# A change to a kernel

A Trainium2 kernel in raw Bass. Each change is traced through the code before it is run; then its result is given, and at the end why.

## The inputs

From the reference program:

~~~python
D_MODEL = 1024
BATCH = 1
SEQ = 256
DEPTH = 4
CHUNK = 64
N_MIXERS = 3
EPS = 1e-6
N_FOX = (DEPTH + 2) // 3
N_S5 = (DEPTH + 1) // 3
N_POOL = DEPTH // 3
FOX_HEADS = 16
FOX_HEAD_DIM = D_MODEL // FOX_HEADS
Q_BLOCK = 128
FOX_IN = 3 * D_MODEL + FOX_HEADS
FORGET_BIAS_CENTER = 3.0
S5_GROUP = 16
S5_GROUPS = D_MODEL // S5_GROUP
S5_STATE = 64
S5_DT_MIN = 1e-3
S5_DT_MAX = 1e-1
POOL_WINDOWS = (2, 4, 8, 16)
POOL_GROUPS = len(POOL_WINDOWS)
POOL_WIDTH = D_MODEL // POOL_GROUPS
D_FF = -(-8 * D_MODEL // (3 * 256)) * 256
F32 = jnp.float32
DEPTH_2 = 2
ROPE_BASE = 10000.0
LN_EPS = 1e-5
NEG = -1e30
RET_HEADS = 4
RET_DIM = 64
RET_W = RET_HEADS * RET_DIM
MLA_HEADS = 8
MLA_NOPE = 64
MLA_ROPE = 32
MLA_V = 64
MLA_Q_RANK = 256
MLA_KV_RANK = 128
MLA_W = MLA_HEADS * MLA_V
MLSTM_HEADS = 4
MLSTM_DIM = 64
MLSTM_W = MLSTM_HEADS * MLSTM_DIM
MLSTM_CONV = 4
MIX_W = RET_W + MLA_W + MLSTM_W
D_IN = sum(IN_SIZES)
D_FF_2 = 2816
N_EXPERTS = 8
TOP_K = 2
D_FF_EXPERT = 3584
def setup_inputs(seed=0):
    out = dict(first_inputs(seed))
    for name, value in second_inputs(seed + 1).items():
        if name != "x":
            out[name + "_2"] = value
    return out
def setup_inputs(seed=0):
    import zlib
    import numpy as np
    out = dict(_drawn_inputs(seed))
    spreads = {}
    factors = {'s5_a_re': 62.792,
     'pool_b': 7.781,
     'ret_gn_w_2': 28.514,
     'mla_q_norm_w_2': 8.0,
     'mla_kv_norm_w_2': 8.0,
     'mlstm_conv_b_2': 8.0,
     'mlstm_b_i_2': 8.0,
     'mlstm_gn_w_2': 8.0,
     'ln1_w_2': 3.332,
     'ln1_b_2': 3.355,
     'ln2_w_2': 3.801,
     'ln2_b_2': 3.406}
    for name, (base, spread) in spreads.items():
        noise = np.random.default_rng([zlib.crc32(name.encode()), seed]).standard_normal(out[name].shape)
        drawn = base * np.exp(spread * noise) if base else spread * noise
        out[name] = jnp.asarray(drawn.astype(out[name].dtype))
    for name, factor in factors.items():
        out[name] = (out[name] * factor).astype(out[name].dtype)
    return out
~~~

## The kernel

This version passes the check below. Parts that the changes do not touch are left out, as marked.

~~~python
from contextlib import ExitStack
import numpy as np
import concourse.bass as bass
from concourse import mybir
P = 128
S = 256
TT = S // P
D = 1024
KD = D // P
DEPTH1 = 4
N_HEADS = 16
HD = 64
D_FF = 2816
# ... lines 14 to 25 left out
NEG = -1e30
RING = 3
PROB_X = 23552
SLOT = 6144
FC = 256
NSUB = FC // P
CAP = 88
EW = 896
ET = EW // P
ET_A = 4
# ... lines 36 to 41 stand in the diff
ALU = mybir.AluOpType
ACT = mybir.ActivationFunctionType
F32 = mybir.dt.float32
BF16 = mybir.dt.bfloat16
# ... lines 46 to 49 left out
def constant_table():
# ... lines 51 to 56 left out
    chunk = np.where(q < (k // 64 + 1) * 64, 0.0, NEG)
    late["mla_mask"] = np.concatenate([chunk, np.zeros((P, P)), chunk], 1)
    up = np.where(q >= k, 0.0, NEG)
# ... lines 60 to 107 left out
    at, out, n = {}, [], 0
    for part in (early, late):
# ... lines 110 to 132 left out
        self.count = {}
# ... lines 134 to 140 left out
    def up(self, name, n=1):
        self.count[name] = self.count.get(name, 0) + n
        return self.value(name)
# ... lines 144 to 146 left out
        reg, adds, before, rounds = self.loops.pop()
# ... lines 148 to 159 left out
def build(nc, inp, table, out):
# ... lines 161 to 163 left out
    with ctx:
        def sb(name, shape, dt=F32):
            return ctx.enter_context(nc.sbuf_tensor(name, shape, dt))
        def sem(name):
            return ctx.enter_context(nc.semaphore(name))
        ring = sb("ring", [P, RING, SLOT])
# ... lines 170 to 177 left out
        arena = sb("arena", [P, ARENA])
# ... lines 179 to 181 left out
        r_diag = sb("norm_scale_diagonal", [P, TT, P])
        r_cols = sb("norm_scale_columns", [P, S])
        heads_b = sb("heads_b", [P, 16])
        ps = ctx.enter_context(nc.psum_tensor("ps", [P, 8, 512], F32))
        def cst(name, p=P, lo=0, n=None):
            a, width = const_at[name]
            if a >= n_early:
                a += LATE_AT - n_early
                return arena[0:p, a + lo:a + (width if n is None else lo + n)]
            return const[0:p, a + lo:a + (width if n is None else lo + n)]
# ... lines 192 to 217 left out
        v_rows = cv(TT, D)
# ... lines 219 to 221 left out
        cv = Carve()
        cv(TT, D)
        silu = cv(2, NSUB * S)
        hid = cv(2, NSUB * S)
# ... lines 226 to 237 stand in the diff
        v_g = cv(8, GPT, CK, C5)
        k_all = cv(8, CK, C5)
        uT = cv(8, S)
        b_zip = cv(C5 + G5 * 2 * C5)
        cv.at = 25616
        s5p = cv(12, G5)
        a_re, a_im, dt5, mag, phi_hi, phi_lo, k_re, k_im, t0, t1, t2, t3 = (s5p[:, i, :] for i in range(12))
# ... lines 245 to 273 left out
        rowv = arena[:, 15360:17408].rearrange("p (a n) -> p a n", a=2)
# ... lines 275 to 321 left out
        loaded = [sem(f"slot_loaded{i}") for i in range(RING)]
        released = [sem(f"slot_released{i}") for i in range(RING)]
# ... lines 324 to 328 left out
        x_part = sem("x_quarters_ready")
        z_ready = sem("normalised_rows_ready")
        norm_loaded = sem("norm_vectors_loaded")
        gate_scaled = sem("gate_scaled")
        t_ready = sem("weight_sums_ready")
# ... lines 334 to 340 stand in the diff
        full_dve = sem("psum_full_for_dve")
        drained_act = sem("act_drained_psum")
        drained_dve = sem("dve_drained_psum")
        act_to_dve = sem("act_result_for_dve")
        dve_to_act = sem("dve_result_for_act")
        dve_to_pe = sem("dve_result_for_pe")
        act_step = sem("act_step_done")
        dve_step = sem("dve_step_done")
        gate_full = sem("gate_full")
        up_full = sem("up_full")
        silu_ready = sem("silu_ready")
        hid_ready = sem("hidden_ready")
# ... lines 353 to 369 left out
        rows_loaded = sem("row_vectors_loaded")
# ... lines 371 to 378 left out
        MAGIC = 1.5 * 2.0 ** 23
        PI = 3.1415925
        TWO_PI_HI, TWO_PI_LO = 6.28125, 2 * np.pi - 6.28125
        block = ctx.enter_context(nc.Block())
# ... lines 383 to 390 stand in the diff
            use = [0]
            sp.dma_start(x[:, :, :], inp["x"][0].rearrange("(t p) d -> p t d", p=P)).then_inc(x_loaded, 16)
            sp.dma_start(const[:, :], table[:, 0:n_early]).then_inc(const_loaded, 16)
            def slot_free():
                slot = use[0] % RING
                use[0] += 1
                if use[0] > RING:
                    sp.wait_ge(released[slot], t.up(f"released{slot}"))
                return slot
            def piece(w, c0, n, kt=KD):
                slot = slot_free()
                dst = ring[:, slot, 0:kt * n].rearrange("p (k n) -> p k n", n=n)
                src = w.rearrange("(k p) n -> p k n", p=P)[:, :, c0:c0 + n]
                cuts = [0, (kt + 2) // 3, (2 * kt + 2) // 3, kt] if kt > 2 else None
                if cuts:
                    for a, b in zip(cuts, cuts[1:]):
                        sp.dma_start(dst[:, a:b], src[:, a:b]).then_inc(loaded[slot], 16)
                else:
                    third = n // 4
                    for a, b in ((0, third), (third, 2 * third), (2 * third, n)):
                        sp.dma_start(dst[:, :, a:b], src[:, :, a:b]).then_inc(loaded[slot], 16)
            def chunk(gate, up, down, f0):
                slot = slot_free()
                for i, w in enumerate((gate, up)):
                    sp.dma_start(ring[:, slot, i * 2048:(i + 1) * 2048].rearrange("p (k n) -> p k n", n=FC),
                                 w.rearrange("(k p) n -> p k n", p=P)[:, :, bass.ds(f0, FC)]).then_inc(loaded[slot], 16)
                sp.dma_start(ring[:, slot, 4096:6144].rearrange("p (s n) -> p s n", n=D),
                             down[bass.ds(f0, FC), :].rearrange("(s p) n -> p s n", p=P)).then_inc(loaded[slot], 16)
            def ffn(key):
# ... lines 420 to 425 stand in the diff
                piece(w, 2048, 512)
                for c0 in (0, D, 512, D + 512):
                    piece(w, c0, 512)
                for c0 in (0, 512):
                    piece(inp["fox_w_out"][j], c0, 512)
            def s5():
                piece(inp["s5_w_in"][0], 0, 512)
                piece(inp["s5_w_in"][0], 512, 512)
                sp.wait_ge(taps_done, 1)
                for c0 in (0, D, 512, D + 512):
                    piece(inp["s5_w_glu"][0], c0, 512)
            def pool():
                piece(inp["pool_w"][0].rearrange("g c d -> (g c) d"), 0, S)
# ... lines 439 to 449 stand in the diff
                    piece(w, c0, n)
                piece(inp["mla_w_uq_2"][l], 0, 768, kt=2)
                piece(inp["mla_w_ukv_2"][l], 0, D, kt=1)
# ... lines 453 to 459 stand in the diff
                    for slot in PIECE_SLOTS[j]:
                        sp.wait_ge(released[slot], t.count[f"released{slot}"] + 1)
                else:
                    sp.wait_ge(z_ready, 4 * TT)
            def expert_stretch(gate, up, down, f0, first):
                def place(j):
                    if first:
                        place_free(j)
                    else:
                        sp.wait_ge(ex_released[j], t.up(f"ex_released{j}"))
# ... lines 470 to 479 left out
                sp.dma_start(pieces[5][:, 0:2 * D].rearrange("p (s n) -> p s n", n=D),
                             down[bass.ds(f0 + ET_A * P, 2 * P), :].rearrange("(p s) n -> p s n", s=2)).then_inc(ex_loaded[5], 16)
                sp.dma_start(pieces[5][:, 2 * D:3 * D], down[bass.ds(f0 + (ET - 1) * P, P), :]).then_inc(ex_loaded[5], 16)
            def moe_pass(b):
                for e in range(N_EXP):
                    gate, up, down = (inp[k][0, e] for k in ("moe_w_gate_2", "moe_w_up_2", "moe_w_down_2"))
                    done = 0
                    if b == e == 0:
                        expert_stretch(gate, up, down, 0, True)
                        done = 1
# ... lines 490 to 494 left out
            sp.wait_ge(overflow_ready, 1)
# ... lines 496 to 503 left out
        def _(act):
# ... lines 505 to 525 left out
            def then(ins):
                ins.then_inc(act_step, 1)
                act.wait_ge(act_step, t.up("act_step"))
            def drain(ins):
                ins.then_inc(drained_act, 1)
                return t.up("drained_act")
            def full():
                act.wait_ge(full_act, t.up("full_act"))
# ... lines 534 to 548 left out
            def ffn(beside=None, fast=True):
                for c in range(N_CH):
                    par = t.count.get("gate_full", 0) % 2
                    t.up("gate_full")
                    act.wait_ge(gate_scaled, t.up("gate_scaled"))
                    g = gu[:, par, 0, :] if fast else silu[:, par, :]
                    act.activation(g, g, ACT.Silu).then_inc(silu_ready, 1)
                    if beside:
                        beside(c)
# ... lines 558 to 688 left out
            def turned_z(base, w, b, l):
                for j in (0, 2):
# ... lines 691 to 695 left out
                    last = drain(ins)
                return last
            def hybrid(l):
# ... lines 699 to 766 left out
                for c in range(4):
                    name, dst = ("ret_gn_w_2", c) if c < 2 else ("mlstm_gn_w_2", 4 + c)
# ... lines 769 to 866 left out
        def _(pe):
            t = Tally()
            use = [0]
            holder = {}
            def take():
                slot = use[0] % RING
                use[0] += 1
                pe.wait_ge(loaded[slot], t.up(f"loaded{slot}", 48))
                return slot
            def claim(*banks):
                for b in banks:
                    if b in holder:
                        pe.wait_ge(*holder.pop(b))
            def to_act(ins, *banks):
                ins.then_inc(full_act, 1)
                tk = (drained_act, t.up("drained_act"))
# ... lines 883 to 885 left out
            def to_dve(ins, *banks):
                ins.then_inc(full_dve, 1)
                tk = (drained_dve, t.up("drained_dve"))
                for b in banks:
                    holder[b] = tk
                return tk
            done_with = []
            def release(slot):
                done_with.append(slot)
            def carry(ins):
                if done_with:
                    ins.then_inc(released[done_with.pop()], 1)
                return ins
            def to_x(ins, part, bank):
                ins.then_inc(full_dve, 1)
                holder[bank] = (x_part, 4 * t.count["ver"] - 7 + part)
# ... lines 902 to 938 left out
            def xT_ready(tks):
                for tk in tks[2:]:
                    pe.wait_ge(*tk)
# ... lines 942 to 954 left out
            def scale_cols(b):
                pe.wait_ge(dve_to_pe, t.up("dve_to_pe"))
                claim(b)
                return to_dve(pe.matmul(ps[:, b, 0:S], lhsT=cst("ones"), rhs=r_diag[:, :, :].rearrange("p i n -> p (i n)"),
                                        start=True, stop=True), b)
            def turn_z(base):
                tks = []
                for i in range(TT):
                    pe.wait_ge(z_ready, t.up("z_ready"))
                    for j in range(4):
                        claim(base + j)
                        for kk in range(2):
                            k = 2 * j + kk
                            ins = pe.transpose(ps[:, base + j, (kk * TT + i) * P:(kk * TT + i + 1) * P],
                                               x[:, i, k * P:(k + 1) * P], ident)
                            if k == i == 0:
                                carry(ins)
# ... lines 972 to 978 stand in the diff
                h_par = h_of(t.count["hid_ready"] % 2)
                w = ring[:, slot, 4096:6144].rearrange("p (s n) -> p s n", n=D)
                def one(s, i, h):
                    return pe.matmul(ps[:, 4 + 2 * i + h, :], lhsT=h_par[:, s * S + i * P:s * S + (i + 1) * P],
                                     rhs=w[:, s, h * 512:(h + 1) * 512], start=(c == s == 0),
                                     stop=(c == N_CH - 1 and s == NSUB - 1), skip_group_check=True)
                if c < N_CH - 1:
                    for s in range(NSUB):
                        for i in range(TT):
                            for h in range(2):
                                ins = one(s, i, h)
                    ins.then_inc(released[slot], 1)
                    return
                t.up("ver")
                for h in range(2):
# ... lines 994 to 1003 stand in the diff
                slots = []
                for c in range(N_CH + 1):
                    if c < N_CH:
                        if c >= 4:
                            pe.wait_ge(turned_kept, c - 3)
                        par = (t.up("chunk") - 1) % 2
                        slot = take()
                        slots.append(slot)
                        claim(2 * par, 2 * par + 1)
                        for half, full in ((0, gate_full), (1, up_full)):
                            w = ring[:, slot, half * 2048:(half + 1) * 2048].rearrange("p (k n) -> p k n", n=FC)
                            for s in range(NSUB):
                                ins = feats(ps[:, 2 * par + half, s * S:(s + 1) * S], w, s * P, P, xT,
                                            waits=waits if c == half == s == 0 else ())
                            ins.then_inc(full, 1)
                        if c == 0:
                            scale_cols(4)
                    if c >= 1:
                        pe.wait_ge(hid_ready, t.count["hid_ready"] + 1)
# ... lines 1023 to 1081 stand in the diff
                    slot, w = wslot(512)
                    for i in range(TT):
                        b = 2 * c + i
                        claim(b)
                        to_x(rows(ps[:, b, :], mixT, i, w, 0, 512, waits=waits if b == 0 else ()), b, b)
                    release(slot)
            def fox(j):
# ... lines 1089 to 1091 left out
                to_dve(feats(ps[0:16, 7, 0:S], w, 512, 16, xT, waits=[(0, waits[1]), (4, waits[3])]), 7)
# ... lines 1093 to 1195 left out
            def s5():
                waits = raw_xT((0, 1, 2, 3))
                for c in range(2):
                    slot, w = wslot(512)
                    for m in range(4):
# ... lines 1201 to 1207 left out
                        if m % 2 == 1:
                            tk = to_dve(ins, b)
# ... lines 1210 to 1213 left out
                for j in range(GPT):
# ... lines 1215 to 1222 left out
                    if j % 2:
                        tk = (to_act, to_dve)[j // 2 % 2](ins, j // 2)
# ... lines 1225 to 1293 left out
            def pool():
# ... lines 1295 to 1298 left out
                for j in range(4):
                    claim(j)
                    mix = cst(f"pool{WINDOWS[j]}")
                    for kk in range(2):
                        k = 2 * j + kk
                        o = ps[:, j, kk * S:(kk + 1) * S]
                        ins = pe.matmul(o, lhsT=xn[:, 0, k * P:(k + 1) * P], rhs=mix[:, 0:S], start=True, stop=False,
                                        skip_group_check=True)
# ... lines 1307 to 1325 left out
            def attend(pairs, scores, v_of, ahead=None, behind=None, bank=lambda h: 6 + h % 2, of_pair=None):
                pt = {}
                for i in range(pairs + 3):
# ... lines 1329 to 1344 left out
                    if i >= 3:
# ... lines 1346 to 1356 left out
                        old_tk, tk = (tk if h else None), to_dve(ins, b)
# ... lines 1358 to 1378 left out
            def hybrid(l, waits):
# ... lines 1380 to 1532 left out
                slots = [wslot(512) for _ in range(2)]
# ... lines 1534 to 1564 left out
            def moe_pass(nth):
# ... lines 1566 to 1590 left out
                def sweep(j, kh, b0, frees, full):
# ... lines 1592 to 1594 left out
                    for f in range(ET):
                        w_f = w_pairs[:, :, f // 2, f % 2] if f < ET - 1 else w[:, :, f * P:(f + 1) * P]
                        bank, c0 = b0 + f // ET_A, f % ET_A * CAP
# ... lines 1598 to 1605 left out
                def down(j, s0, n, frees):
                    pe.wait_ge(ex_loaded[j], t.up(f"ex_loaded{j}", EX_LOADS[j]))
                    pe.wait_ge(hid_ready, t.up("hid_ready"))
                    w = pieces[j].rearrange("p (s n) -> p s n", n=D)
                    for m in range(KD):
                        o = ps[:, 4 + m // 4, (m % 4) * CAP:(m % 4 + 1) * CAP]
                        for s in range(n):
                            for h in HALVES:
                                ins = pe.matmul(o[h], lhsT=w[:, s, m * P + h.start:m * P + h.stop],
                                                rhs=hid_e[:, (s0 + s) * CAP:(s0 + s + 1) * CAP], start=False, stop=False,
                                                skip_group_check=True)
                                if m == s == h.start == 0:
                                    ins.then_inc(ex_released[frees], 1)
                    return ins
# ... lines 1620 to 1633 left out
                with pe.Fori(0, N_EXP) as e:
# ... lines 1635 to 1640 left out
                    for b in (4, 5):
                        pe.matmul(ps[:, b, :], lhsT=zeros[0:1, 0:P], rhs=zeros[0:1, :], start=True, stop=False,
                                  skip_group_check=True)
# ... lines 1644 to 1688 left out
            pe.matmul(pos, lhsT=cst("before"), rhs=sel.rearrange("p i e -> p (i e)"), start=True, stop=False,
                      skip_group_check=True)
# ... lines 1691 to 1699 left out
        def _(dve):
            t = Tally()
            def then(ins):
                ins.then_inc(dve_step, 1)
                dve.wait_ge(dve_step, t.up("dve_step"))
# ... lines 1705 to 1707 left out
            def signal(which, n=1):
                signal_op().then_inc(which, n)
            def drain(ins):
                ins.then_inc(drained_dve, 1)
                return t.up("drained_dve")
            def full():
                dve.wait_ge(full_dve, t.up("full_dve"))
            def raw_xT(g, banks, sums=True):
                for j, b in enumerate(banks):
# ... lines 1717 to 1721 left out
                    if sums and j == 1:
                        dve.wait_ge(drained_dve, t.value("drained_dve"))
                        token_sums(early=True)
                if sums:
                    dve.wait_ge(drained_dve, t.value("drained_dve"))
                    token_sums(early=False)
            def token_sums(early):
                (a11, a12), (a21, a22) = xA
                tt = dve.tensor_tensor
                if early:
                    tt(S3, a11, a21, ALU.subtract).then_inc(s_ready, 1)
                    t.up("s_ready")
                    return
                for o, a, b, op in ((S1, a21, a22, ALU.add), (S2, S1, a11, ALU.subtract), (S4, a12, S2, ALU.subtract)):
                    tt(o, a, b, op).then_inc(s_ready, 1)
                    dve.wait_ge(s_ready, t.up("s_ready"))
            def weight_sums(c, nth):
                use = FAST_USE[nth] + c
                slot, par = use % RING, (N_CH * (nth + 1) + c) % 2
                dve.wait_ge(loaded[slot], 48 * (use // RING + 1))
                (b11, b12), (b21, b22) = blocks(slot)
                t3, t2, t4 = (t_sum[:, par, i] for i in range(3))
                tt = dve.tensor_tensor
                then(tt(t3, b22, b12, ALU.subtract))
                then(tt(b12, b12, b11, ALU.subtract))
# ... lines 1747 to 1752 stand in the diff
                for i in range(TT):
                    ins = dve.tensor_scalar(r_diag[:, i, :], ident, small[:, 6 + i:7 + i], None, ALU.mult)
                ins.then_inc(dve_to_pe, 1)
            def scale_cols(b):
                full()
                dve.wait_ge(drained_dve, drain(dve.tensor_copy(r_cols[:, :], ps[:, b, 0:S])))
# ... lines 1759 to 1769 left out
            def add_x(o, src, alpha):
                if alpha is None:
                    return dve.tensor_tensor(o, o, src, ALU.add)
                return dve.scalar_tensor_tensor(out=o, in0=o, scalar=alpha, in1=src, op0=ALU.mult, op1=ALU.add)
# ... lines 1774 to 1776 left out
            def add_down(alpha):
                for h in range(2):
                    for i in range(TT):
                        full()
                        ins = add_x(x[:, i, h * 512:(h + 1) * 512], ps[:, 4 + 2 * i + h, :], alpha)
                        if alpha is None:
                            ins.then_inc(x_part, 1)
                        else:
                            normalise(ins, i, h)
            def ffn_plain(beside):
                scale_cols(4)
                for c in range(N_CH):
                    par = t.count.get("up_full", 0) % 2
                    dve.wait_ge(gate_full, t.count.get("up_full", 0) + 1)
                    dve.tensor_tensor(two(silu[:, par, :]), two(ps[:, 2 * par, :]), r_two, ALU.mult).then_inc(gate_scaled, 1)
                    dve.wait_ge(up_full, t.up("up_full"))
                    then(dve.tensor_tensor(two(hid[:, par, :]), two(ps[:, 2 * par + 1, :]), r_two, ALU.mult))
                    dve.wait_ge(silu_ready, t.up("silu_ready"))
                    dve.tensor_tensor(hid[:, par, :], silu[:, par, :], hid[:, par, :], ALU.mult).then_inc(hid_ready, 1)
# ... lines 1796 to 1802 stand in the diff
                u2, u3, u4 = (u_sum[:, i] for i in range(3))
# ... lines 1804 to 1809 stand in the diff
                        weight_sums(1, nth)
                    dve.wait_ge(gate_full, t.count.get("up_full", 0) + 1)
                    then(dve.tensor_copy(u2, prod(bA, 0)))
                    tt(out(0, 0), u2, prod(bD, 0), ALU.add)
                    then(tt(u2, u2, prod(bA, 1), ALU.add))
                    dve.wait_ge(mid_full, t.up("mid_full"))
                    tt(u3, u2, prod(bB, 0), ALU.add)
                    then(tt(u4, u2, prod(bB, 1), ALU.add))
                    tt(out(1, 1), u3, prod(bB, 1), ALU.add)
                    dve.wait_ge(up_full, t.up("up_full"))
# ... lines 1820 to 1839 stand in the diff
                        full()
                        ins = add_x(x[:, i, c * 512:(c + 1) * 512], ps[:, banks[2 * c + i], :], alpha)
                        if alpha is None:
                            ins.then_inc(x_part, 1)
                        else:
                            normalise(ins, i, c)
            def fox(j):
# ... lines 1847 to 1852 left out
                dve.wait_ge(drained_dve, drain(ins))
# ... lines 1854 to 1867 left out
                then(dve.tensor_tensor_scan(negC[0:16, :], cst("ones", 16, 0, 1).to_broadcast([16, S]), f_buf[0:16, 3, :],
                                            0.0, ALU.mult, ALU.add))
                dve.tensor_copy(negC[HD:HD + 16, :], negC[0:16, :]).then_inc(dve_to_pe, 1)
                if j == 0:
                    s5_signs()
                def project(i):
# ... lines 1874 to 1876 left out
                    drain(dve.tensor_tensor(kT[:, i, :], ps[:, 7, S:2 * S], r_cols[:, :], ALU.mult))
# ... lines 1878 to 2021 left out
            def s5():
# ... lines 2023 to 2096 left out
                for c in range(2):
                    for i in range(TT):
                        full()
                        dve.wait_ge(act_to_dve, t.up("act_to_dve"))
                        b = 4 * c + i
                        tt = dve.tensor_tensor
                        dve.wait_ge(drained_dve, drain(tt(glu[:, 2 * c + i, :], glu[:, 2 * c + i, :], ps[:, b, :], ALU.mult)))
                        xs = x[:, i, c * 512:(c + 1) * 512]
# ... lines 2105 to 2120 stand in the diff
                    dve.wait_ge(act_to_dve, t.up("act_to_dve"))
                    then(dve.reciprocal(small[:, 6 + i:7 + i], small[:, 4 + i:5 + i]))
                    dve.tensor_scalar(xn[:, i, :], x[:, i, :], small[:, 6 + i:7 + i], None, ALU.mult).then_inc(dve_to_pe, 1)
                for i in range(TT):
                    ins = dve.tensor_tensor(x[:, i, :], x[:, i, :], rowv[:, 0, :], ALU.add)
# ... lines 2126 to 2132 left out
                dve.wait_ge(drained_dve, t.value("drained_dve"))
                weight_sums(0, 1)
                mix_out(banks=(4, 5, 6, 7))
            dve.memset(zeros[:, :], 0.0).then_inc(hid_ready, 1)
# ... lines 2137 to 2143 left out
            dve.wait_ge(drained_dve, drain(dve.tensor_copy(vec[:, 0:VEC_TOTAL], ps[:, 7, 0:VEC_TOTAL])))
# ... lines 2145 to 2160 left out
            def normalise(ins, i, h):
                dve.wait_ge(drained_dve, drain(ins))
                then(dve.bn_stats(small[:, 36 + 12 * i + 6 * h:42 + 12 * i + 6 * h], x[:, i, h * 512:(h + 1) * 512]))
                if h:
                    dve.bn_aggr(small[:, 60 + 2 * i:62 + 2 * i], small[:, 36 + 12 * i:48 + 12 * i]).then_inc(dve_to_act, 1)
                    dve.wait_ge(act_to_dve, t.up("act_to_dve"))
                    then(dve.reciprocal(small[:, 6 + i:7 + i], small[:, 4 + i:5 + i]))
                    dve.tensor_scalar(x[:, i, :], x[:, i, :], small[:, 60 + 2 * i:61 + 2 * i], small[:, 6 + i:7 + i],
                                      ALU.subtract, ALU.mult).then_inc(z_ready, 1)
# ... lines 2170 to 2193 left out
                def then(ins):
                    ins.then_inc(late_step, 1)
                    dve.wait_ge(late_step, t.up("late_step"))
# ... lines 2197 to 2246 left out
                then(dve.tensor_tensor_scan(g[:, 3, :], cst("ones", 4, 0, 1).to_broadcast([4, S]), g[:, 7, :], 0.0,
                                            ALU.mult, ALU.add))
# ... lines 2249 to 2415 left out
            lg, mx, ixf, oh1, oh2, sel, gate, posm, wgt, dif = (route[:, i] for i in range(10))
# ... lines 2417 to 2455 left out
~~~

## The check

Each version is built for the chip and then run in the instruction-level simulator with its race detector on. The run must end, and the outputs must be finite and agree with the reference within bounds. A version can fail by a data race, a semaphore race, a deadlock, NaN or inf, wrong values, a read of memory that it has not written, or a refusal by the build. The simulator fills memory that was never written with NaN and refuses most reads of bytes that still belong to an earlier tile.

## Change 1, to the kernel above

~~~diff
--- before.py
+++ after.py
@@ -36,6 +36,11 @@
 ET_B = ET - ET_A
 NCK, CK = 32, 8
 ARENA = 26384
+N_CH = D_FF // FC
+DOWN_LOADS = [range(1)] + [range(a, a + 2) for a in range(1, N_CH, 2)]
+FFN_USE = N_CH + len(DOWN_LOADS)
+HID_SLOT = FFN_USE - 3
+POOL_USE = 8 + N_CH + 6 + FFN_USE
 LATE_AT = 17408
 HALVES = (slice(0, 64), slice(64, 128))
 PASSES = -(-S // CAP)
@@ -226,12 +231,22 @@
         gu = arena[:, cv.at - 4 * NSUB * S:cv.at].rearrange("p (a u n) -> p a u n", a=2, u=2)
         t_sum = cv(2, 3 * 2 * 4 * P).rearrange("p a (t u k n) -> p a t u k n", t=3, u=2, k=4)
         u_sum = cv(3, 2 * P).rearrange("p a (u n) -> p a u n", u=2)
+        t_flat = t_sum.rearrange("p a t u k n -> p a t (u k n)")
+        h_sum = arena[:, 11008:11008 + 3 * N_CH * P].rearrange("p (t c n) -> p t c n", t=3, n=P)
         s_sum = arena[:, 13312:15360].rearrange("p (a k n) -> p a k n", a=4, k=4)
         S1, S2, S3, S4 = (s_sum[:, i] for i in range(4))
         xA = [[xT[:, 4 * h:4 * h + 4, i * P:(i + 1) * P] for h in range(2)] for i in range(TT)]
         def blocks(slot):
             w = ring[:, slot, 0:4096].rearrange("p (u k n) -> p u k n", u=2, n=FC)
             return [[w[:, :, 4 * h:4 * h + 4, f * P:(f + 1) * P] for f in range(2)] for h in range(2)]
+        def kept(use0, c, n=1):
+            at = 4096 + c % 4 * NSUB * S
+            return ring[:, (use0 + HID_SLOT + c // 4) % RING, at:at + n * NSUB * S]
+        def down_blocks(slot, n):
+            w = ring[:, slot, 0:n * NSUB * D].rearrange("p (q s n) -> p q s n", q=n, s=NSUB)
+            return [[w[:, :, s, h * 512:(h + 1) * 512] for h in range(2)] for s in range(2)]
+        def down_sums_at(par, n):
+            return (t_flat[:, par, i, 0:512 * n].rearrange("p (q n) -> p q n", n=512) for i in range(3))
         cv = Carve()
         cv(2 * TT * D)
         wT = cv(8, GPT, P)
@@ -334,7 +349,13 @@
         s_ready = sem("token_sums_ready")
         mid_full = sem("middle_products_full")
         prods_read = sem("products_read")
-        FAST_USE = [25, 37, 56, 76]
+        FAST_USE = [8 + N_CH + 6]
+        for between in (1, 8, 9):
+            FAST_USE.append(FAST_USE[-1] + FFN_USE + between)
+        down_full = sem("down_products_full")
+        down_read = sem("down_products_read")
+        sums_used = sem("down_weight_sums_used")
+        h_ready = sem("hidden_sums_ready")
         def x_at(ver):
             return (x_part, 4 * (ver - 1)) if 2 <= ver <= 9 else (x_ready, 1 if ver == 1 else ver - 8)
         full_act = sem("psum_full_for_act")
@@ -383,8 +404,6 @@
         gu1 = inp["ffn_w_gate_up"]
         FFNS = {("a", i): (gu1[i, :, 0:D_FF], gu1[i, :, D_FF:2 * D_FF], inp["ffn_w_down"][i]) for i in range(DEPTH1)}
         FFNS["b"] = (inp["ffn_w_gate_2"][0], inp["ffn_w_up_2"][0], inp["ffn_w_down_2"][0])
-        N_CH = D_FF // FC
-        POOL_USE = 8 + N_CH + 6 + N_CH
         @block.sync
         def _(sp):
             t = Tally()
@@ -420,6 +439,21 @@
                 gate, up, down = FFNS[key]
                 for c in range(N_CH):
                     chunk(gate, up, down, c * FC)
+            def ffn_two(key):
+                gate, up, down = FFNS[key]
+                for c in range(N_CH):
+                    slot = slot_free()
+                    dst = ring[:, slot, 0:4096].rearrange("p (u k n) -> p u k n", u=2, n=FC)
+                    g, u = (w.rearrange("(k p) n -> p k n", p=P)[:, :, c * FC:(c + 1) * FC] for w in (gate, up))
+                    sp.dma_start(dst[:, 0], g).then_inc(loaded[slot], 16)
+                    for k in (0, 4):
+                        sp.dma_start(dst[:, 1, k:k + 4], u[:, k:k + 4]).then_inc(loaded[slot], 16)
+                for cs in DOWN_LOADS:
+                    slot, n = slot_free(), NSUB * len(cs)
+                    dst = ring[:, slot, 0:n * D].rearrange("p (s n) -> p s n", n=D)
+                    w = down[cs[0] * FC:(cs[0] + len(cs)) * FC, :].rearrange("(s p) n -> p s n", p=P)
+                    for a, b, lo, hi in ((0, n // 2, 0, D), (n // 2, n, 0, 512), (n // 2, n, 512, D)):
+                        sp.dma_start(dst[:, a:b, lo:hi], w[:, a:b, lo:hi]).then_inc(loaded[slot], 16)
             def fox(j):
                 w = inp["fox_w_in"][j]
                 piece(w, 2560, 528)
@@ -439,11 +473,11 @@
             fox(0)
             ffn(("a", 0))
             s5()
-            ffn(("a", 1))
+            ffn_two(("a", 1))
             pool()
-            ffn(("a", 2))
+            ffn_two(("a", 2))
             fox(1)
-            ffn(("a", 3))
+            ffn_two(("a", 3))
             def hybrid(l):
                 w = inp["w_in_2"][l]
                 for c0, n in ((0, 512), (512, 512), (1440, 512), (1952, 520), (1024, 416)):
@@ -453,7 +487,7 @@
                 for c0 in (0, 512):
                     piece(inp["w_out_2"][l], c0, 512)
             hybrid(0)
-            ffn("b")
+            ffn_two("b")
             hybrid(1)
             def place_free(j):
                 if j < N_PIECES - 1:
@@ -972,7 +1006,7 @@
                         if i == TT - 1:
                             tks.append((2 * j, (to_act if j % 2 == 0 else to_dve)(ins, base + j)))
                 return tks
-            def down(c, slot, h_of, plain=True):
+            def down(c, slot, h_of):
                 if c == 0:
                     claim(4, 5, 6, 7)
                 pe.wait_ge(hid_ready, t.up("hid_ready"))
@@ -994,10 +1028,7 @@
                     for i in range(TT):
                         for s in range(NSUB):
                             ins = one(s, i, h)
-                        if plain:
-                            to_x(ins, 2 * h + i, 4 + 2 * i + h)
-                        else:
-                            to_dve(ins, 4 + 2 * i + h)
+                        to_x(ins, 2 * h + i, 4 + 2 * i + h)
                 release(slot)
             def ffn_plain(tks, beside):
                 waits = [(0, tks[1]), (4, tks[3])]
@@ -1023,59 +1054,99 @@
                         beside(c)
                         down(c - 1, slots[c - 1], lambda par: hid[:, par, :])
             def ffn(w11, w12, w22, banks=(0, 2, 1, 3), plain=True):
-                bA, bB, bD, bC = banks
                 turn0 = t.count.get("s_ready", 0)
                 t.up("s_ready", 4)
-                slots = []
-                for c in range(N_CH + 1):
-                    if c < N_CH:
-                        par = (t.up("chunk") - 1) % 2
-                        n = t.up("fast") - 1
-                        slot = take()
-                        slots.append(slot)
-                        if c == 0:
-                            for tk in w11:
-                                pe.wait_ge(*tk)
-                        else:
-                            pe.wait_ge(prods_read, n)
-                        (b11, b12), (b21, b22) = blocks(slot)
-                        t3, t2, t4 = (t_sum[:, par, i] for i in range(3))
-                        (a11, a12), (a21, a22) = xA
-                        def product(bank, at, x_of, w_of):
-                            if c == 0 and at == 0:
-                                claim(bank)
-                            for u in range(2):
-                                o = ps[:, bank, at + u * P:at + (u + 1) * P]
-                                for k in range(4):
-                                    for h in HALVES:
-                                        ins = pe.matmul(o[h], lhsT=w_of[:, u, k, h], rhs=x_of[:, k, :], start=(k == 0),
-                                                        stop=(k == 3))
-                                        carry(ins)
-                            return ins
-                        product(bA, 0, a11, b11)
-                        for tk in w12 if c == 0 else ():
+                use0 = use[0]
+                fast0 = t.count.get("fast", 0)
+                sums0 = t.count.get("t_ready", 0)
+                hid0 = t.count["hid_ready"]
+                (a11, a12), (a21, a22) = xA
+                for c in range(N_CH):
+                    par = (t.up("chunk") - 1) % 2
+                    t.up("fast")
+                    slot = take()
+                    bA, bB, bD, bC = banks if c % 2 == 0 else (4, 5, 6, 7)
+                    if c == 0:
+                        for tk in w11:
                             pe.wait_ge(*tk)
-                        product(bD, 0, a12, b21)
-                        pe.wait_ge(t_ready, n + 1)
-                        if c == 0:
-                            pe.wait_ge(s_ready, turn0 + 1)
-                        product(bB, 0, S3, t3)
-                        for tk in w22 if c == 0 else ():
-                            pe.wait_ge(*tk)
-                        product(bC, 0, a22, t4)
-                        if c == 0:
-                            pe.wait_ge(s_ready, turn0 + 3)
-                        product(bA, 2 * P, S2, t2).then_inc(gate_full, 1)
-                        product(bB, 2 * P, S1, b12).then_inc(mid_full, 1)
-                        if c == 0:
-                            pe.wait_ge(s_ready, turn0 + 4)
-                        product(bC, 2 * P, S4, b22).then_inc(up_full, 1)
-                        if c == 0 and plain:
-                            scale_cols(4)
-                    if c >= 1:
-                        down(c - 1, slots[c - 1], lambda par: gu[:, par, 0, :], plain)
-                for b in banks:
-                    holder[b] = (prods_read, t.count["fast"])
+                    elif c >= 2:
+                        pe.wait_ge(prods_read, fast0 + c - 1)
+                    (b11, b12), (b21, b22) = blocks(slot)
+                    t3, t2, t4 = (t_sum[:, par, i] for i in range(3))
+                    def product(bank, at, x_of, w_of):
+                        if c < 2 and at == 0:
+                            claim(bank)
+                        for u in range(2):
+                            o = ps[:, bank, at + u * P:at + (u + 1) * P]
+                            for k in range(4):
+                                for h in HALVES:
+                                    ins = pe.matmul(o[h], lhsT=w_of[:, u, k, h], rhs=x_of[:, k, :], start=(k == 0),
+                                                    stop=(k == 3))
+                                    carry(ins)
+                        return ins
+                    product(bA, 0, a11, b11)
+                    for tk in w12 if c == 0 else ():
+                        pe.wait_ge(*tk)
+                    product(bD, 0, a12, b21)
+                    pe.wait_ge(t_ready, sums0 + c + 1)
+                    if c == 0:
+                        pe.wait_ge(s_ready, turn0 + 1)
+                    product(bB, 0, S3, t3)
+                    for tk in w22 if c == 0 else ():
+                        pe.wait_ge(*tk)
+                    product(bC, 0, a22, t4)
+                    if c == 0:
+                        pe.wait_ge(s_ready, turn0 + 3)
+                    product(bA, 2 * P, S2, t2).then_inc(gate_full, 1)
+                    product(bB, 2 * P, S1, b12).then_inc(mid_full, 1)
+                    if c == 0:
+                        pe.wait_ge(s_ready, turn0 + 4)
+                    product(bC, 2 * P, S4, b22).then_inc(up_full, 1)
+                    release(slot)
+                    if c == 0 and plain:
+                        pe.wait_ge(dve_to_pe, t.up("dve_to_pe"))
+                        to_dve(pe.matmul(ps[:, bD, S:2 * S], lhsT=cst("ones"),
+                                         rhs=r_diag[:, :, :].rearrange("p i n -> p (i n)"), start=True, stop=True))
+                order = ((3, 5), (4, 4), (5, 6), (1, 0), (2, 1), (6, 2), (7, 3))
+                drained0 = t.count["drained_dve"]
+                last_order = ((1, 0), (2, 1), (6, 2), (7, 3), (4, 4), (3, 5), (5, 6))
+                for n, cs in enumerate(DOWN_LOADS):
+                    last = n == len(DOWN_LOADS) - 1
+                    slot = take()
+                    (b11, b12), (b21, b22) = down_blocks(slot, len(cs))
+                    t3, t2, t4 = down_sums_at((t.count["chunk"] + N_CH + n) % 2, len(cs))
+                    pe.wait_ge(hid_ready, hid0 + cs[-1] + 1)
+                    pe.wait_ge(h_ready, t.count.get("h_ready", 0) + cs[-1] // 4 + 1)
+                    pe.wait_ge(t_ready, sums0 + N_CH + n + 1)
+                    if n == 0:
+                        pe.wait_ge(prods_read, fast0 + N_CH - 1)
+                    for which, bank in last_order if last else order:
+                        if n == 0 and bank == 0:
+                            pe.wait_ge(prods_read, fast0 + N_CH)
+                        for q, c in enumerate(cs):
+                            h = kept(use0, c).rearrange("p (f i n) -> p f i n", f=2, i=2)
+                            lhs, rhs = {1: (h[:, 0, 0], b11), 2: (h[:, 1, 0], b21), 3: (h_sum[:, 2, c], b22),
+                                        4: (h[:, 1, 1], t4), 5: (h_sum[:, 0, c], b12), 6: (h_sum[:, 1, c], t2),
+                                        7: (h[:, 0, 1], t3)}[which]
+                            ins = carry(pe.matmul(ps[:, bank, :], lhsT=lhs, rhs=rhs[:, q, :], start=(n == 0),
+                                                  stop=(last and q == len(cs) - 1), skip_group_check=True))
+                        if last:
+                            ins.then_inc(down_full, 1)
+                            if which in (2, 4, 5):
+                                part = {2: 0, 4: 1, 5: 3}[which]
+                                holder[bank] = (x_part, 4 * t.count["ver"] - 3 + part) if plain else (drained_dve, drained0 + part + 1)
+                            else:
+                                holder[bank] = (down_read, t.up("down_read"))
+                    release(slot)
+                    if not last:
+                        ins.then_inc(sums_used, 1)
+                t.up("h_ready", 3)
+                t.up("t_ready", FFN_USE)
+                t.up("hid_ready", N_CH)
+                t.up("ver")
+                if not plain:
+                    t.up("drained_dve", 4)
+                holder[7] = (prods_read, t.count["fast"])
             def mix_out(waits):
                 t.up("ver")
                 for c in range(2):
@@ -1747,6 +1818,30 @@
                 then(tt(t2, b22, b12, ALU.subtract))
                 ins = tt(t4, b21, t2, ALU.subtract)
                 ins.then_inc(t_ready, 1)
+            def down_sums(n, nth):
+                use, cs = FAST_USE[nth] + N_CH + n, DOWN_LOADS[n]
+                slot = use % RING
+                dve.wait_ge(loaded[slot], 48 * (use // RING + 1))
+                if n >= 2:
+                    dve.wait_ge(sums_used, t.count.get("sums_used", 0) + n - 1)
+                (b11, b12), (b21, b22) = down_blocks(slot, len(cs))
+                t3, t2, t4 = down_sums_at((N_CH * (nth + 1) + 9 + n) % 2, len(cs))
+                tt = dve.tensor_tensor
+                then(tt(t3, b22, b12, ALU.subtract))
+                then(tt(b12, b12, b11, ALU.subtract))
+                then(tt(t2, b22, b12, ALU.subtract))
+                tt(t4, b21, t2, ALU.subtract).then_inc(t_ready, 1)
+            def hidden_sums(g, nth):
+                n = min(4, N_CH - 4 * g)
+                dve.wait_ge(hid_ready, 1 + N_CH * (nth + 1) + 4 * g + n)
+                h = kept(FAST_USE[nth], 4 * g, n).rearrange("p (c f i n) -> p c f i n", c=n, f=2, i=2)
+                h11, h12, h21, h22 = h[:, :, 0, 0], h[:, :, 1, 0], h[:, :, 0, 1], h[:, :, 1, 1]
+                s1, s2, s4 = (h_sum[:, i, 4 * g:4 * g + n] for i in range(3))
+                tt = dve.tensor_tensor
+                then(tt(s1, h21, h22, ALU.add))
+                tt(h21, h11, h21, ALU.subtract)
+                then(tt(s2, s1, h11, ALU.subtract))
+                tt(s4, h12, s2, ALU.subtract).then_inc(h_ready, 1)
             def scale_diag():
                 dve.wait_ge(act_to_dve, t.up("act_to_dve"))
                 then(dve.reciprocal(small[:, 6:8], small[:, 4:6]))
@@ -1796,7 +1891,6 @@
                     beside(c)
                 add_down(None)
             def ffn(nth, alpha=None, beside=None, banks=(0, 2, 1, 3)):
-                bA, bB, bD, bC = banks
                 tt = dve.tensor_tensor
                 def prod(bank, n):
                     return ps[:, bank, 2 * P * n:2 * P * (n + 1)].rearrange("p (u n) -> p u n", u=2)
@@ -1804,6 +1898,7 @@
                 for c in range(N_CH):
                     par = t.count.get("up_full", 0) % 2
                     g, u = gu[:, par, 0, :], gu[:, par, 1, :]
+                    bA, bB, bD, bC = banks if c % 2 == 0 else (4, 5, 6, 7)
                     def out(f, i):
                         return gu[:, par, :, f * S + i * P:f * S + (i + 1) * P]
                     if c == 0:
@@ -1820,20 +1915,62 @@
                     tt(out(1, 0), u4, prod(bC, 1), ALU.add)
                     tt(out(0, 1), u3, prod(bC, 0), ALU.add).then_inc(prods_read, 1)
                     dve.wait_ge(prods_read, t.up("prods_read"))
-                    if 0 < c < N_CH - 1:
-                        weight_sums(c + 1, nth)
+                    if c + 2 < N_CH:
+                        weight_sums(c + 2, nth)
+                    else:
+                        down_sums(c + 2 - N_CH, nth)
                     if alpha is None:
                         if c == 0:
-                            scale_cols(4)
+                            full()
+                            dve.wait_ge(drained_dve, drain(dve.tensor_copy(r_cols[:, :], ps[:, bD, S:2 * S])))
                         tt(two(g), two(g), r_two, ALU.mult).then_inc(gate_scaled, 1)
                         then(tt(two(u), two(u), r_two, ALU.mult))
                     else:
                         signal(gate_scaled, 1)
                     dve.wait_ge(silu_ready, t.up("silu_ready"))
-                    tt(g, g, u, ALU.mult).then_inc(hid_ready, 1)
-                    if beside:
-                        beside(c)
-                add_down(alpha)
+                    tt(kept(FAST_USE[nth], c), g, u, ALU.mult).then_inc(hid_ready, 1)
+                    if c in (4, 8):
+                        hidden_sums(c // 4 - 1, nth)
+                hidden_sums(2, nth)
+                for n in range(2, len(DOWN_LOADS)):
+                    down_sums(n, nth)
+                t.up("sums_used", len(DOWN_LOADS) - 1)
+                if beside:
+                    beside()
+                add_products(alpha)
+            def add_products(alpha):
+                tt = dve.tensor_tensor
+                v2, v3 = (gu[:, 0, i, :] for i in range(2))
+                quarter = [[x[:, i, h * 512:(h + 1) * 512] for h in range(2)] for i in range(TT)]
+                def product_full():
+                    dve.wait_ge(down_full, t.up("down_full"))
+                def done(ins, i, h):
+                    if alpha is None:
+                        ins.then_inc(x_part, 1)
+                    else:
+                        normalise(ins, i, h)
+                def read(ins):
+                    ins.then_inc(down_read, 1)
+                    dve.wait_ge(down_read, t.up("down_read"))
+                product_full()
+                read(dve.tensor_copy(v2, ps[:, 0, :]))
+                then(add_x(quarter[0][0], v2, alpha))
+                product_full()
+                done(tt(quarter[0][0], quarter[0][0], ps[:, 1, :], ALU.add), 0, 0)
+                product_full()
+                read(tt(v2, v2, ps[:, 2, :], ALU.add))
+                then(add_x(quarter[0][1], v2, alpha))
+                product_full()
+                read(tt(v3, v2, ps[:, 3, :], ALU.add))
+                then(add_x(quarter[1][0], v3, alpha))
+                then(add_x(quarter[1][1], v3, alpha))
+                product_full()
+                done(tt(quarter[1][0], quarter[1][0], ps[:, 4, :], ALU.add), 1, 0)
+                product_full()
+                read(tt(quarter[0][1], quarter[0][1], ps[:, 5, :], ALU.add))
+                product_full()
+                done(tt(quarter[0][1], quarter[0][1], ps[:, 6, :], ALU.add), 0, 1)
+                done(tt(quarter[1][1], quarter[1][1], ps[:, 6, :], ALU.add), 1, 1)
             def mix_out(alpha=None, banks=(0, 1, 2, 3)):
                 for c in range(2):
                     for i in range(TT):
@@ -2105,16 +2242,15 @@
                         tt(xs, xs, glu[:, 2 * c + i, :], ALU.add).then_inc(x_part, 1)
                     if c == 0:
                         weight_sums(0, 0)
-            def pool_weights(c):
-                if c == N_CH - 1:
-                    dve.wait_ge(rows_loaded, t.up("rows_loaded", 32))
-                    slot, uses = POOL_USE % RING, POOL_USE // RING + 1
-                    dve.wait_ge(loaded[slot], 48 * uses)
-                    w = ring[:, slot, 0:2048].rearrange("p (g k n) -> p g k n", g=4, k=2)
-                    by_group = rowv[:, 1, :].rearrange("p (g n) -> p g n", g=4).unsqueeze(2).to_broadcast([P, 4, 2, S])
-                    then(dve.tensor_tensor(w, w, by_group, ALU.mult))
-                    then(dve.tensor_tensor(rowv[:, 0, :], rowv[:, 0, :], rowv[:, 1, :], ALU.mult))
-                    signal(dve_to_pe, 1)
+            def pool_weights():
+                dve.wait_ge(rows_loaded, t.up("rows_loaded", 32))
+                slot, uses = POOL_USE % RING, POOL_USE // RING + 1
+                dve.wait_ge(loaded[slot], 48 * uses)
+                w = ring[:, slot, 0:2048].rearrange("p (g k n) -> p g k n", g=4, k=2)
+                by_group = rowv[:, 1, :].rearrange("p (g n) -> p g n", g=4).unsqueeze(2).to_broadcast([P, 4, 2, S])
+                then(dve.tensor_tensor(w, w, by_group, ALU.mult))
+                then(dve.tensor_tensor(rowv[:, 0, :], rowv[:, 0, :], rowv[:, 1, :], ALU.mult))
+                signal(dve_to_pe, 1)
             def pool():
                 dve.wait_ge(late_loaded, 16)
                 for i in range(TT):
~~~

### Trace

1. The hunks, in order.
 - Constants: N_CH and POOL_USE (now with FFN_USE) move to the top; DOWN_LOADS, FFN_USE, HID_SLOT are added there.
 - Buffers: `t_flat`, `h_sum` at arena 11008, `kept` in ring columns 4096 and up, `down_blocks`, `down_sums_at`.
 - Semaphores: FAST_USE is computed; `down_full`, `down_read`, `sums_used`, `h_ready` are added.
 - SP: `ffn_two` loads gate/up, then down weights, into separate slots; four calls change.
 - PE: `down` loses `plain`; `ffn` runs all gate/up chunks, then seven-product down loads, on banks 0 to 7.
 - DVE: `down_sums`, `hidden_sums`, a rewritten `ffn`, `add_products`, and `pool_weights()` without a chunk argument.

2. Counts. N_CH = 2816/256 = 11. DOWN_LOADS is [0], [1,2], [3,4], [5,6], [7,8], [9,10], so 6 loads. FFN_USE = 17, HID_SLOT = 14, POOL_USE = 42. SP takes 8 uses for fox, 11 for the plain ffn and 6 for s5, which gives 25; then 42 for pool, 43, 60, 68 after fox, 85, and 94 after nine hybrid pieces. FAST_USE = [25, 43, 68, 94]. These agree, and each slot gets three DMAs, 48.

3. Does `kept` collide with a weight load? Gate/up loads fill 0:4096 and down loads at most 4*1024 = 4096, while `kept` holds 4096:6144. The next fox piece is 8*528 = 4224 wide. For use0 = 43 it is use 60, slot 0, and group 0 of `kept` sits in slot (43+14)%3 = 0. Use 60 waits for the release of use 57, which is n = 3; chunks 0 to 3 were read by n = 2. This closes.

4. Can the releases deadlock? `release(slot)` of chunk c rides on the first matmul of chunk c+1. `weight_sums(c + 2)` on DVE needs the load that waits for the release of chunk c-1, carried by chunk c, whose products DVE has already read. `down_sums(2)` needs the release of use 10, carried by the first matmul of n = 0; that one waits for hidden 0, `h_ready` 1, `t_ready` sums0+12 and `prods_read` fast0+10, all given by DVE earlier. No cycle appears.

5. PSUM banks. Even chunks use 0, 2, 1, 3 and odd ones 4 to 7. Chunk c ≥ 2 waits for `prods_read` fast0+c-1, which is chunk c-2 read out. Load n = 0 waits for fast0+10 (chunk 9, banks 4 to 7) and begins with banks 5, 4, 6; before bank 0 it waits for fast0+11. No collision here. The extra scale matmul goes to bank bD at S:2S, past the product at 0:256, in a bank whose read by DVE follows `full()`.

6. Where does `h_sum` lie? `h_sum = arena[:, 11008:11008 + 3 * N_CH * P]` is 3*11*128 = 4224 columns, 11008 to 15232. The three parts of 1408 columns are t=0 at 11008:12416, t=1 at 12416:13824, t=2 at 13824:15232. The unchanged line `s_sum = arena[:, 13312:15360]` splits into four of 512: S1 13312:13824, S2 13824:14336, S3 14336:14848, S4 14848:15360. Both are absolute columns of one arena, so they overlap. Are the token sums dead by then?

7. PE reads S1 to S4 in every chunk: `product(bB, 0, S3, t3)`, `product(bA, 2 * P, S2, t2)`, `product(bB, 2 * P, S1, b12)`, `product(bC, 2 * P, S4, b22)`, c = 0 to 10. DVE writes them once per ffn, before chunk 0. At c = 4 DVE runs `hidden_sums(0, nth)`: g = 0, n = 4, and `tt(s4, h12, s2, ALU.subtract)` writes `h_sum[:, 2, 0:4]`, columns 13824:14336, which is exactly S2. Chunks 5 to 10 still have to read S2.

8. Does any wait order this write against PE? Chunk 5 on PE waits for its slot, `prods_read` fast0+4 (chunk 3) and `t_ready` sums0+6. DVE gave the sums of chunk 5 at c = 3, so chunk 5 may read S2 while DVE works on chunk 4 and then on `hidden_sums(0)`. The latter waits only for `hid_ready`, which DVE itself raised. Nothing on DVE waits for `gate_full` of chunk 5 before that write. The accesses to 13824:14336 are unordered, and chunks read after the write would take hidden sums for token sums. At c = 8, `hidden_sums(1)` does the same to S3 (13824+512 = 14336:14848). The Trainium skill's overview states that engines run in parallel and synchronise only through semaphores, and that unsynchronised access to the same memory is a hazard.

9. Parity of `t_sum` in the down loads. PE uses `(t.count["chunk"] + N_CH + n) % 2` after its loop. The in-loop parity, base+c, agrees with DVE's `N_CH * (nth + 1) + c`; after the loop the count is base+11, so PE takes base+22+n. DVE takes `N_CH * (nth + 1) + 9 + n`, base+9+n. These differ by 13, an odd number, so the halves are opposite. For nth = 0, n = 0: PE 33%2 = 1, DVE 20%2 = 0.

10. Consequence: n = 0 on PE reads half 1, which held chunk 10's weight sums and which `down_sums(1)` then rewrites. PE waits only for `t_ready` sums0+12, given by `down_sums(0)`; `down_sums(1)` has no `sums_used` wait since n < 2. The reads of t4, t2, t3 by which = 4, 6, 7 are therefore unordered with those writes. A second fault, later in the same ffn, with wrong weight sums as well.

11. `add_products`: seven `down_full` increments meet seven `product_full()` calls, in the order of `last_order`: banks 0, 1, 2, 3, 4, 5, 6. Bank 6 is read twice after the last one. Four `down_read` steps match four `holder` entries (which = 1, 6, 7, 3). This closes.

12. Ranking. The first fault met is the S2 overwrite at c = 4 of the first fast ffn: a DVE write and PE reads with no ordering, which the race detector should name before any output is compared. The parity fault follows as another race. Both would also give wrong values, but the race comes earlier. The forecast is a data race.

Verdict before the run: it fails with a data race (chance of passing: 3 in 100).

### Result

The version failed with a data race.

~~~text
PsumBankConflict: PSUM bank conflict (core 0): PE WRITE(ps) and the earlier DVE READ(ps) both use PSUM bank 0, partitions 0-31, and nothing orders them: the earlier instruction is DVE instruction #370 and engine PE is only synchronized with DVE instructions through #364.
Prior Instruction I-14616 : DVE TensorTensor wait:S[dve_step_done]>=147 out=[dt.float32@arena_set+3072:[[26384, 128], [512, 2], [1, 128]]] in=[dt.float32@arena_set+10240:[[26384, 128], [1, 256]], dt.float32@ps_set:[[4096, 128], [1, 256]]] op=AluOpType.add 
Current Instruction I-5286 :  PE Matmult wait:S[dve_result_for_pe]>=15 out=[dt.float32@ps_set+256:[[4096, 128], [1, 256]]] in=[dt.float32@norm_scale_diagonal_set:[[256, 128], [1, 256]], dt.float32@const_set+640:[[1194, 128], [1, 128]]] start_tensor_calc=True stop_tensor_calc=True tile_size=(128, 128) tile_position=(0, 0)  update:S[psum_full_for_dve]++1
~~~

## Trying a fix

The PE matmul reads `norm_scale_diagonal` and writes `ps_set+256`: it is the chunk 0 scale product at `ps[:, bD, S:2 * S]`. DVE #370 adds `ps_set` columns 0:256 to `u2` at 10240: `tt(out(0, 0), u2, prod(bD, 0), ALU.add)`. So bD is bank 0 here, likely by a left-out `banks` argument. `gate_full` releases that read, and PE's `dve_to_pe` wait does not order the write after it; disjoint columns share a bank. The change moved the product out of its own claimed bank. It needs a bank that chunk 0 does not use, held until DVE drains it. Bank 7 suits: chunk 1 claims it last. Steps 6 to 10 hold for `h_sum` and parity; both need mending: group 0 clear of S1 to S4, group 1 after chunk 10, and PE on DVE's half.

~~~diff
--- before.py
+++ after.py
@@ -233,5 +233,5 @@
         u_sum = cv(3, 2 * P).rearrange("p a (u n) -> p a u n", u=2)
         t_flat = t_sum.rearrange("p a t u k n -> p a t (u k n)")
-        h_sum = arena[:, 11008:11008 + 3 * N_CH * P].rearrange("p (t c n) -> p t c n", t=3, n=P)
+        h_sum = arena[:, 11008:11008 + 3 * N_CH * P].rearrange("p (c t n) -> p t c n", t=3, n=P)
         s_sum = arena[:, 13312:15360].rearrange("p (a k n) -> p a k n", a=4, k=4)
         S1, S2, S3, S4 = (s_sum[:, i] for i in range(4))
@@ -1105,7 +1105,5 @@
                     release(slot)
                     if c == 0 and plain:
-                        pe.wait_ge(dve_to_pe, t.up("dve_to_pe"))
-                        to_dve(pe.matmul(ps[:, bD, S:2 * S], lhsT=cst("ones"),
-                                         rhs=r_diag[:, :, :].rearrange("p i n -> p (i n)"), start=True, stop=True))
+                        scale_cols(7)
                 order = ((3, 5), (4, 4), (5, 6), (1, 0), (2, 1), (6, 2), (7, 3))
                 drained0 = t.count["drained_dve"]
@@ -1115,5 +1113,5 @@
                     slot = take()
                     (b11, b12), (b21, b22) = down_blocks(slot, len(cs))
-                    t3, t2, t4 = down_sums_at((t.count["chunk"] + N_CH + n) % 2, len(cs))
+                    t3, t2, t4 = down_sums_at((t.count["chunk"] + n) % 2, len(cs))
                     pe.wait_ge(hid_ready, hid0 + cs[-1] + 1)
                     pe.wait_ge(h_ready, t.count.get("h_ready", 0) + cs[-1] // 4 + 1)
@@ -1922,6 +1920,5 @@
                     if alpha is None:
                         if c == 0:
-                            full()
-                            dve.wait_ge(drained_dve, drain(dve.tensor_copy(r_cols[:, :], ps[:, bD, S:2 * S])))
+                            scale_cols(7)
                         tt(two(g), two(g), r_two, ALU.mult).then_inc(gate_scaled, 1)
                         then(tt(two(u), two(u), r_two, ALU.mult))
@@ -1930,6 +1927,7 @@
                     dve.wait_ge(silu_ready, t.up("silu_ready"))
                     tt(kept(FAST_USE[nth], c), g, u, ALU.mult).then_inc(hid_ready, 1)
-                    if c in (4, 8):
-                        hidden_sums(c // 4 - 1, nth)
+                    if c == 4:
+                        hidden_sums(0, nth)
+                hidden_sums(1, nth)
                 hidden_sums(2, nth)
                 for n in range(2, len(DOWN_LOADS)):
~~~

Chunk 1 claims bank 7 and waits for the drain that follows DVE's copy, so the scale product meets no other user. Group 0 of `h_sum` now ends at 12544, below 13312; groups 1 and 2 follow chunk 10's `up_full`. Both engines use the same half. Loads 0 and 1 need only group 0, so no cycle arises. The main risk is a hidden fault in left-out ScalarE code or in what else lives at 11008:15232. Chance of passing: 66 in 100.

The patched version passed the check.

The run confirms that the patched version passes the check, not on a chip. The patch cures the bank conflict. It gives up the beside-chunk place of `hidden_sums(1)`, and chunk 1's bank 7 product waits for the drain. DVE could drain before `weight_sums(2)`. The `h_sum` and parity hunks were never run alone, so neither is proven. That bank 7 is free in chunk 0 rests on a left-out `banks` argument.

## Why change 1 failed

Before the change `scale_cols(4)` protected these lines: it claimed a bank outside the gate/up banks and recorded its drain as the holder. The deciding rule stands in the message and in the Trainium skill's PSUM page: two engines on one bank and quadrant collide even at disjoint columns, and the chip raises `PSUM_COLLISION` instead of stalling. A chip would be harmed too, if the two overlap in time (not run).

The trace in hindsight. The outcome was reached by a wrong cause. Step 5 decided it: "in a bank whose read by DVE follows `full()`" is false, since `prod(bD, 0)` of the same bank is read after `gate_full`, before `full()`; only the copy into `r_cols` follows it. Step 5 also took the default for granted: "Even chunks use 0, 2, 1, 3" would make `bD` bank 1.
Step 12: "The first fault met is the S2 overwrite at c = 4" is false; the bank conflict in chunk 0 comes earlier.
Steps 6 to 10 recount correctly. Those two faults are real in the code, but no run showed them: the first stopped earlier, and the patched version mends both. Step 8 leaves out that `hidden_sums(1)` also writes 12928:13440, which reaches into S1 from 13312.

To carry over. When a change places a matmul in spare columns of a PSUM bank that another engine also uses, check that each of that engine's reads and writes in the bank, at any column on the same 32-partition quadrants, is ordered before or after the matmul, and not only the read of the new columns.
